# A change to a kernel

A Trainium2 kernel in Tile. Each change is traced through the code before it is run; then its result is given, and at the end why.

## The reference

~~~python
import math
import jax, jax.numpy as jnp
from jax import lax
import numpy as np
D_MODEL = 1024
BATCH = 1
SEQ = 2048
DEPTH = 1
CHUNK = 64
BAND_PREV = 8
BAND = (BAND_PREV + 1) * CHUNK
REL_CLIP = 256
N_REL = REL_CLIP + CHUNK
W_A = D_MODEL // 2
HEAD_A = 64
H_A = W_A // HEAD_A
W_B = D_MODEL // 2
HEAD_B = 64
H_B = W_B // HEAD_B
DECAY_LORA = 64
A_LORA = 64
GATE_LORA = 128
D_FF = 4 * D_MODEL
ATT_COLS = 3 * W_A
RWKV_COLS = 3 * W_B + DECAY_LORA + A_LORA + GATE_LORA
GATE_COLS = 2 * D_MODEL
IN_COLS = ATT_COLS + RWKV_COLS + GATE_COLS
RMS_EPS = 1e-6
GN_EPS = HEAD_B * 1e-5
NEG_INF = -1e30
kernel_name = "chunked_attn_rwkv7_gated_hybrid"
def rms_norm(x, g):
    xf = x.astype(jnp.float32)
    y = xf * lax.rsqrt(jnp.mean(xf * xf, axis=-1, keepdims=True) + RMS_EPS)
    return (y * g.astype(jnp.float32)).astype(x.dtype)
def chunk_band_attention(q, k, v, rel_bias):
    b, s, h, d = q.shape
    nc = s // CHUNK
    qc = q.reshape(b, nc, CHUNK, h, d)
    pad = ((0, 0), (BAND_PREV * CHUNK, 0), (0, 0), (0, 0))
    kp = jnp.pad(k, pad).reshape(b, nc + BAND_PREV, CHUNK, h, d)
    vp = jnp.pad(v, pad).reshape(b, nc + BAND_PREV, CHUNK, h, d)
    kb = jnp.concatenate([kp[:, o:o + nc] for o in range(BAND_PREV + 1)], axis=2)
    vb = jnp.concatenate([vp[:, o:o + nc] for o in range(BAND_PREV + 1)], axis=2)
    scores = jnp.einsum('bnqhd,bnkhd->bnhqk', qc, kb).astype(jnp.float32) * (d ** -0.5)
    qi = jnp.arange(CHUNK)[:, None]
    kj = jnp.arange(BAND)[None, :]
    dist = qi + BAND_PREV * CHUNK - kj
    idx = jnp.clip(dist, -(CHUNK - 1), REL_CLIP) + (CHUNK - 1)
    bias = rel_bias.astype(jnp.float32)[:, idx]
    valid = (jnp.arange(nc)[:, None] - BAND_PREV + kj // CHUNK) >= 0
    scores = jnp.where(valid[None, :, None, None, :], scores + bias[None, None], NEG_INF)
    p = jax.nn.softmax(scores, axis=-1)
    out = jnp.einsum('bnhqk,bnkhd->bnqhd', p.astype(vb.dtype), vb)
    return out.reshape(b, s, h * d)
def rwkv7_time_mix(p, shift_mu, w0, w2, a0, a2, g2, k_k, k_a, r_k, ln_x_w, ln_x_b):
    b, s, _ = p.shape
    prev = jnp.pad(p, ((0, 0), (1, 0), (0, 0)))[:, :-1]
    p = p + (prev - p) * shift_mu
    splits = [W_B, 2 * W_B, 3 * W_B, 3 * W_B + DECAY_LORA, 3 * W_B + DECAY_LORA + A_LORA]
    r, k, v, cw, ca, cg = jnp.split(p, splits, axis=-1)
    w_log = -jax.nn.softplus(-(w0 + jnp.tanh(cw) @ w2)) - 0.5
    decay = jnp.exp(-jnp.exp(w_log.astype(jnp.float32)))
    a = jax.nn.sigmoid(a0 + ca @ a2)
    g = jax.nn.sigmoid(cg) @ g2
    def heads(t):
        return t.reshape(b, s, H_B, HEAD_B).astype(jnp.float32)
    kk = heads(k * k_k)
    kk = kk / jnp.maximum(jnp.sqrt(jnp.sum(kk * kk, axis=-1, keepdims=True)), 1e-12)
    k = k * (1.0 + (a - 1.0) * k_a)
    r_h, k_h, v_h, a_h, w_h = heads(r), heads(k), heads(v), heads(a), heads(decay)
    def step(state, inp):
        r_t, w_t, k_t, v_t, aa_t, bb_t = inp
        sa = jnp.einsum('bhij,bhj->bhi', state, aa_t)
        state = (state * w_t[:, :, None, :] + sa[..., None] * bb_t[:, :, None, :]
                 + v_t[..., None] * k_t[:, :, None, :])
        y = jnp.einsum('bhij,bhj->bhi', state, r_t)
        return state, y
    xs = tuple(jnp.moveaxis(t, 1, 0) for t in (r_h, w_h, k_h, v_h, -kk, kk * a_h))
    init = jnp.zeros((b, H_B, HEAD_B, HEAD_B), jnp.float32)
    _, ys = lax.scan(step, init, xs)
    y = jnp.moveaxis(ys, 0, 1)
    mu = jnp.mean(y, axis=-1, keepdims=True)
    var = jnp.mean(jnp.square(y - mu), axis=-1, keepdims=True)
    yn = (y - mu) * lax.rsqrt(var + GN_EPS)
    gn_w = ln_x_w.reshape(H_B, HEAD_B).astype(jnp.float32)
    gn_b = ln_x_b.reshape(H_B, HEAD_B).astype(jnp.float32)
    yn = yn * gn_w + gn_b
    bonus = jnp.sum(r_h * k_h * r_k.astype(jnp.float32), axis=-1, keepdims=True) * v_h
    out = (yn + bonus) * heads(g)
    return out.reshape(b, s, W_B).astype(p.dtype)
def setup_inputs(seed: int = 0) -> dict:
    key = jax.random.key(seed)
    ks = jax.random.split(key, 24)
    L = DEPTH
    def nrm(k, shape, scale):
        return jax.random.normal(k, shape, jnp.float32) * scale
    return {
        "x": nrm(ks[0], (BATCH, SEQ, D_MODEL), 1.0),
        "pre_mix_g": 1.0 + nrm(ks[1], (L, D_MODEL), 0.05),
        "w_in": nrm(ks[2], (L, D_MODEL, IN_COLS), D_MODEL ** -0.5),
        "gate_bias": nrm(ks[3], (L, GATE_COLS), 0.1),
        "rel_bias": nrm(ks[4], (L, H_A, N_REL), 0.5),
        "shift_mu": jax.random.uniform(ks[5], (L, RWKV_COLS), jnp.float32),
        "w0": jax.random.uniform(ks[6], (L, W_B), jnp.float32, -5.0, 0.5),
        "w2": nrm(ks[7], (L, DECAY_LORA, W_B), 0.1),
        "a0": nrm(ks[8], (L, W_B), 0.1),
        "a2": nrm(ks[9], (L, A_LORA, W_B), A_LORA ** -0.5),
        "g2": nrm(ks[10], (L, GATE_LORA, W_B), GATE_LORA ** -0.5),
        "k_k": 0.85 + nrm(ks[11], (L, W_B), 0.05),
        "k_a": 1.0 + nrm(ks[12], (L, W_B), 0.05),
        "r_k": nrm(ks[13], (L, H_B, HEAD_B), 0.1),
        "ln_x_w": 1.0 + nrm(ks[14], (L, W_B), 0.05),
        "ln_x_b": nrm(ks[15], (L, W_B), 0.05),
        "proj_a": nrm(ks[16], (L, W_A, D_MODEL), W_A ** -0.5),
        "proj_b": nrm(ks[17], (L, W_B, D_MODEL), W_B ** -0.5),
        "w_out": nrm(ks[18], (L, D_MODEL, D_MODEL), D_MODEL ** -0.5),
        "post_mix_g": 1.0 + nrm(ks[19], (L, D_MODEL), 0.05),
        "pre_ffn_g": 1.0 + nrm(ks[20], (L, D_MODEL), 0.05),
        "w_up": nrm(ks[21], (L, D_MODEL, D_FF), D_MODEL ** -0.5),
        "w_down": nrm(ks[22], (L, D_FF, D_MODEL), D_FF ** -0.5),
        "post_ffn_g": 1.0 + nrm(ks[23], (L, D_MODEL), 0.05),
    }
def reference(x, pre_mix_g, w_in, gate_bias, rel_bias, shift_mu, w0, w2, a0, a2, g2,
              k_k, k_a, r_k, ln_x_w, ln_x_b, proj_a, proj_b, w_out, post_mix_g,
              pre_ffn_g, w_up, w_down, post_ffn_g):
    b, s, _ = x.shape
    for l in range(DEPTH):
        h = rms_norm(x, pre_mix_g[l])
        proj = h @ w_in[l]
        p_att = proj[..., :ATT_COLS]
        p_rwkv = proj[..., ATT_COLS:ATT_COLS + RWKV_COLS]
        p_gate = proj[..., ATT_COLS + RWKV_COLS:] + gate_bias[l]
        q, k, v = jnp.split(p_att, 3, axis=-1)
        shp = (b, s, H_A, HEAD_A)
        y_a = chunk_band_attention(q.reshape(shp), k.reshape(shp), v.reshape(shp), rel_bias[l])
        y_b = rwkv7_time_mix(p_rwkv, shift_mu[l], w0[l], w2[l], a0[l], a2[l], g2[l],
                             k_k[l], k_a[l], r_k[l], ln_x_w[l], ln_x_b[l])
        gate_a = jax.nn.sigmoid(p_gate[..., :D_MODEL])
        gate_b = jax.nn.sigmoid(p_gate[..., D_MODEL:])
        merged = gate_a * (y_a @ proj_a[l]) + gate_b * (y_b @ proj_b[l])
        x = x + rms_norm(merged @ w_out[l], post_mix_g[l])
        hf = rms_norm(x, pre_ffn_g[l])
        u = jnp.square(jax.nn.relu(hf @ w_up[l])) @ w_down[l]
        x = x + rms_norm(u, post_ffn_g[l])
    return x
_drawn_inputs = setup_inputs
def setup_inputs(seed=0):
    import zlib
    import numpy as np
    out = dict(_drawn_inputs(seed))
    spreads = {}
    factors = {}
    for name, (base, spread) in spreads.items():
        noise = np.random.default_rng([zlib.crc32(name.encode()), seed]).standard_normal(out[name].shape)
        drawn = base * np.exp(spread * noise) if base else spread * noise
        out[name] = __import__('jax').numpy.asarray(drawn.astype(out[name].dtype))
    for name, factor in factors.items():
        out[name] = (out[name] * factor).astype(out[name].dtype)
    return out
~~~

## The kernel

This version passes the check below. Parts that the changes do not touch are left out, as marked.

~~~python
import math
from contextlib import ExitStack
import concourse.bass as bass
import concourse.tile as tile
from concourse import mybir
from concourse.masks import make_identity
F32 = mybir.dt.float32
BF16 = mybir.dt.bfloat16
F32R = mybir.dt.float32r
AF = mybir.ActivationFunctionType
ALU = mybir.AluOpType
AX = mybir.AxisListType
PSUM = bass.MemoryType.PSUM
DRAM = bass.MemoryType.DRAM
P = 128
D = 1024
KB = D // P
FF = 4096
HW = 512
NP = 4
G = 512
GT = G // P
# ... lines 23 to 34 left out
def advance(steps, n=None):
    while n is None or n > 0:
        if next(steps, steps) is steps:
            return
        n = n and n - 1
class Block:
# ... lines 41 to 44 left out
    def wsplit(self, src, tag, k, n, raw_tag="raw", bufs=2):
# ... lines 46 to 48 left out
        nc.sync.dma_start(raw, src)
# ... lines 50 to 53 left out
    def split(self, hi, lo, src):
        self.nc.scalar.copy(hi, src)
        self.nc.vector.tensor_tensor(lo, src, hi.bitcast(F32), ALU.subtract)
# ... lines 57 to 64 left out
    def dense(self, col):
        wh, wl = self.wsplit(
            self.a["w_in"][:, col : col + P].rearrange("(k p) n -> p k n", p=P), "w", KB, P
        )
        ps = self.pd.tile([P, G], F32, tag="d", name="psd")
        self.mm = self.mm3(ps, [(wh[:, k], wl[:, k], self.h[0][:, k], self.h[1][:, k]) for k in range(KB)])
        return ps
    def rstd(self, pool, ssq, scale, eps, post=None):
        nc = self.nc
        v = pool.tile([P, 1], F32, tag="rs_v", bufs=4, name="rs_v")
        nc.gpsimd.tensor_scalar(v, ssq, scale, eps, ALU.mult, ALU.add)
# ... lines 76 to 82 left out
    def gain(self, pool, src, name, bufs=1):
        t = pool.tile([P, D], F32, tag="gain", bufs=bufs, name=name)
        self.nc.sync.dma_start(t, src[None, :].to_broadcast((P, D)))
        return t
    def transpose_split(self, pt, src, hi, lo, tok):
        nc = self.nc
        for h in range(2):
            ps = pt.tile([P, 4, P], F32, tag="tr", name="pstr")
            for j in range(4):
                k = h * 4 + j
                nc.tensor.transpose(ps[:, j], src[:, k * P : (k + 1) * P], self.ident)
            hv, lv = hi[:, h * 4 : h * 4 + 4, tok], lo[:, h * 4 : h * 4 + 4, tok]
            nc.scalar.copy(hv, ps)
            nc.vector.tensor_tensor(lv, ps, hv.bitcast(F32), ALU.subtract)
    def constants(self, ctx, mixing):
        tc, nc, a = self.tc, self.nc, self.a
        keep = ctx.enter_context(tc.tile_pool(name="const", bufs=1))
        cp = mixing.enter_context(tc.tile_pool(name="mconst", bufs=1, side="right"))
        dp = ctx.enter_context(tc.tile_pool(name="scratch", bufs=1, space=DRAM))
# ... lines 102 to 106 left out
        self.g2c = keep.tile([P, KB], F32, name="g2c")
# ... lines 108 to 119 left out
        nc.vector.scalar_tensor_tensor(
            self.cmat, self.bones, -1.0 / C, self.ident, op0=ALU.mult, op1=ALU.add
# ... lines 122 to 140 left out
        rows = [("gate_bias", 16), ("shift_mu", 14), ("w0", 4), ("a0", 4), ("k_k", 4),
                ("k_a", 4), ("r_k", 4), ("ln_x_w", 4), ("ln_x_b", 4), ("pre_ffn_g", 8)]
        nrow = sum(n for _, n in rows)
# ... lines 144 to 146 left out
        with tc.tile_pool(name="setup", bufs=1, side="right") as sp, \
             tc.tile_pool(name="setup_ps", bufs=1, space=PSUM, side="right") as pp:
            eye = sp.tile([2, 32, 16], F32, name="eye")
# ... lines 150 to 153 left out
            yield
            raw = sp.tile([nrow, P], F32, name="rows")
            at, off = 0, {}
            for name, n in rows:
# ... lines 158 to 161 left out
            for x in ("w2", "a2"):
                raw2.append(sp.tile([P, HW], F32, name="raw2"+x))
# ... lines 164 to 168 left out
            for par in range(2):
# ... lines 170 to 173 left out
                nc.vector.tensor_tensor(
                    self.wl[par][r], raw2[par][r], self.wh[par][r].bitcast(F32), ALU.subtract
                )
            self.build_bias(sp, dp)
            eyeb = sp.tile([2, 512], BF16, name="eyeb")
# ... lines 179 to 188 left out
        def derived(name, src, n, s1, s2=None):
            t = cp.tile([P, n], F32, name=name)
            if s2 is None:
                nc.vector.tensor_scalar(t, src, s1, None, ALU.mult)
            else:
                nc.vector.tensor_scalar(t, src, s1, s2, ALU.mult, ALU.add)
# ... lines 195 to 211 left out
        nc.vector.tensor_copy(self.g2c, view("pre_ffn_g", KB))
# ... lines 213 to 215 left out
        self.x1 = [dp.tile([G, D], F32, name=f"x1_{g}") for g in range(self.NG)]
        self.od = [[dp.tile([P, D], F32, name=f"od{g}_{t}") for t in range(GT)] for g in range(self.NG)]
        self.ht = [dp.tile([P, KB, G], F32, name=f"ht{g}") for g in range(self.NG)]
        self.xd = [[dp.tile([P, 2, G], F32, name=f"xd{q}_{i}") for i in range(FF // P // 4)] for q in range(7)]
        self.wd = [[dp.tile([P, 2, G], F32, name=f"wd{q}_{i}") for i in range(FF // P // 4)] for q in range(4)]
        self.td = [dp.tile([P, 4, KB // 2, G], F32, name=f"td{h}") for h in range(self.NG // 2)]
        self.gd = [dp.tile([P, G], F32, name=f"gd{i}") for i in range(2 * KB)]
        self.md = [dp.tile([P, G], F32, name=f"md{i}") for i in range(KB)]
        self.yd = [dp.tile([P, G], F32, name=f"yd{p}") for p in range(NP)]
        self.bvd = [dp.tile([P, G], F32, name=f"bvd{p}") for p in range(NP)]
    def alloc_h(self):
        hi = self.hp.tile([P, KB, G], F32R, tag="hh", name="hh")
        lo = self.hp.tile([P, KB, G], F32R, tag="hl", name="hl")
        return hi, lo
    def phase_norm(self, g, sp, pt, ahead=2):
        self.h = self.alloc_h()
        gt = self.gain(sp, self.a["pre_mix_g"], "g_pre", ahead if ahead == 2 else 1)
        for t in range(GT):
            x = sp.tile([P, D], F32, tag="x", bufs=ahead, name="x")
            self.nc.sync.dma_start(x, self.a["x"][g * G + t * P : g * G + (t + 1) * P])
            self.norm_tile(sp, pt, x, gt, *self.h, slice(t * P, (t + 1) * P), ahead)
            yield
    def norm_tile(self, sp, pt, x, gt, hi, lo, tok, ahead=2):
        nc = self.nc
        xn = sp.tile([P, D], F32, tag="xn", bufs=ahead, name="xn")
        ssq = sp.tile([P, 1], F32, tag="ssq", bufs=4, name="ssq")
        nc.scalar.activation(xn, x, AF.Square, accum_out=ssq)
        r = self.rstd(sp, ssq, 1.0 / D, RMS_EPS)
        nc.vector.scalar_tensor_tensor(xn, x, r, gt, op0=ALU.mult, op1=ALU.mult)
        self.transpose_split(pt, xn, hi, lo, tok)
    def mix(self, g, blk, out):
# ... lines 247 to 253 left out
        nc.vector.scalar_tensor_tensor(
            out, pr[:, 0:G], self.mu[:, blk : blk + 1], out, op0=ALU.mult, op1=ALU.add
# ... lines 256 to 258 left out
    def lora_wa(self, g):
        nc, lp = self.nc, self.lp
        rows = [slice(0, C), slice(C, P)]
# ... lines 262 to 265 left out
        for par in range(2):
            r, o = rows[par], rows[1 - par]
            t = lp.tile([P, G], F32R, tag="l" + "hl"[par], name="lora")
            nc.scalar.copy(t[r], lw[r])
            nc.vector.tensor_tensor(t[o], lw[r], t[r].bitcast(F32), ALU.subtract)
            self.lo.append(t)
# ... lines 272 to 277 left out
    def lora_g(self, g):
# ... lines 279 to 286 left out
        nc.vector.tensor_scalar(lg, lg, 1.0, 0.5, ALU.add, ALU.mult)
        self.lg = [lp.tile([P, G], F32R, tag="l" + x, name="lora_g") for x in "hl"]
        self.split(*self.lg, lg)
    def rwkv_pre(self, g, p, rp, NA, between=lambda: None):
# ... lines 291 to 307 left out
        nc.vector.tensor_scalar(tw, tw, -0.5 * DEC, -0.5 * DEC, ALU.mult, ALU.add)
        cum = tw
        nc.vector.tensor_tensor_scan(cum, self.reset, tw, 0.0, op0=ALU.mult, op1=ALU.add)
# ... lines 311 to 357 left out
        nc.vector.scalar_tensor_tensor(ta, ta, 1.0, k, op0=ALU.add, op1=ALU.mult)
# ... lines 359 to 379 left out
        for h in range(2):
            src = psv[h * C : h * C + C]
            nc.scalar.copy(SVv[C:P, h, :, 0], src[:, :, 0:C])
            nc.scalar.copy(SVv[0:C, h, :, 1], src[:, :, C:P])
# ... lines 384 to 400 left out
        for h in range(2):
            cs = slice(h * 4, h * 4 + 4)
            both = [self.pa.tile([P, 4, P], F32, tag="a", name="ps_A") for _ in range(2)]
            for j in range(4):
                c = h * 4 + j
                for par, psA in enumerate(both):
# ... lines 407 to 412 left out
            for par, psA in enumerate(both):
# ... lines 414 to 426 left out
    def rwkv_inverse(self, NA, rp):
# ... lines 428 to 435 left out
        for s in range(31):
# ... lines 437 to 444 left out
            nc.vector.tensor_tensor(X[:, s + 1 : 32, 0:m], X[:, s + 1 : 32, 0:m], t, ALU.add)
            yield
# ... lines 447 to 478 left out
    def rwkv_trans(self, p, R):
        nc, xp = self.nc, self.xp
        AR, SV, XT, BR = (R[x] for x in ("AR", "SV", "XT", "BR"))
        rows = [slice(0, C), slice(C, P)]
        halves = [slice(0, 4), slice(4, 8)]
        WA = xp.tile([P, NC, 2, C], F32, tag="WA", bufs=1, name="WA")
        for h, cs in enumerate(halves):
# ... lines 486 to 488 left out
            for par in range(2):
                nc.scalar.copy(WA[rows[par], cs, 0], ps[rows[par], :, par * C : par * C + C])
        ps = self.pa.tile([P, NC, C], F32, tag="a", name="ps_w")
        for c in range(NC):
            for par in range(2):
                ow = rows[1 - par]
                nc.tensor.matmul(ps[rows[par], c], AR[ow, c, par], SV[ow, c, par], start=True, stop=True)
        nc.scalar.copy(WA[:, :, 1], ps)
        yield
        GT = xp.tile([P, NC, C], F32, tag="GT", bufs=1, name="GT")
        for h, cs in enumerate(halves):
            ps = self.pa.tile([P, 4, 2, C], F32, tag="a", name="ps_ug")
            for j in range(4):
                c = h * 4 + j
                for par in range(2):
                    nc.tensor.matmul(ps[rows[par], j], XT[rows[par], c], WA[rows[par], c], start=True, stop=True)
            nc.scalar.copy(GT[:, cs], ps[:, :, 0])
            for par in range(2):
                nc.scalar.copy(SV[rows[par], cs, par], ps[rows[par], :, 1])
        yield
        TQ = xp.tile([P, NC, 2, C], F32, tag="TQ", name="TQ")
        for h, cs in enumerate(halves):
            ps = self.pa.tile([P, 4, 2, C], F32, tag="a", name="ps_tq")
            for j in range(4):
                c = h * 4 + j
                for par in range(2):
                    nc.tensor.matmul(
                        ps[rows[par], j], GT[rows[par], c], BR[rows[par], c, par], start=True, stop=True
                    )
            nc.vector.tensor_tensor(
                TQ[:, cs, 0], ps[:, :, 0], self.id64[:, None, :].to_broadcast((P, 4, C)), ALU.add
            )
            nc.vector.tensor_tensor(TQ[:, cs, 1], ps[:, :, 1], AR[:, cs, 2], ALU.add)
        yield
# ... lines 523 to 525 left out
        for c in range(NC):
            for par in range(2):
                nc.tensor.matmul(ps[rows[par], c], BR[:, c, par, 0], SV[:, c, par], start=True, stop=True)
        nc.vector.tensor_tensor(S0, ps, R["gC"][:, :, None].to_broadcast((P, NC, C)), ALU.mult)
        for c in range(NC):
            for par in range(2):
                nc.tensor.matmul(Y[rows[par], c], BR[:, c, par, 1], SV[:, c, par], start=c == 0, stop=False)
        R["TQ"], R["S0"] = TQ, S0
        R["ST"] = xp.tile([P, NC - 1, C], F32, tag="ST", name="ST")
    def rwkv_chunk(self, p, c, R):
# ... lines 536 to 539 left out
        rows = [slice(0, C), slice(C, P)]
        for r in rows:
            nc.tensor.matmul(ps[r], TQ[r, c, 0], S[r], start=True, stop=True)
        for r in rows:
            nc.tensor.matmul(Y[r, c], TQ[r, c, 1], S[r], start=False, stop=c == NC - 1)
        nc.vector.scalar_tensor_tensor(
            ST[:, c] if c < NC - 1 else self.st[p], ps, R["gC"][:, c : c + 1], R["S0"][:, c],
            op0=ALU.mult, op1=ALU.add,
        )
    def rwkv_post(self, p, R):
# ... lines 550 to 553 left out
        yq = self.tmp("yq").rearrange("p (c t) -> p c t", t=C)
        nc.scalar.activation(yq, Y, AF.Square)
        var = self.sp.tile([P, NC], F32, tag="var", bufs=2, name="var")
        nc.vector.tensor_reduce(var, yq, AX.X, ALU.add)
        nc.gpsimd.tensor_scalar(var, var, 1.0 / C, GN_EPS, ALU.mult, ALU.add)
        rs = self.sp.tile([P, NC], F32, tag="grs", bufs=2, name="grs")
        nc.gpsimd.tensor_tensor(rs, var, self.nhalf, ALU.pow)
        yn = self.tmp("yn").rearrange("p (c t) -> p c t", t=C)
        nc.vector.tensor_tensor(yn, Y, rs[:, :, None].to_broadcast((P, NC, C)), ALU.mult)
        yield
        yf = self.tmp("yf")
        yf3 = yf.rearrange("p (c t) -> p c t", t=C)
        for h in range(2):
            ps = self.pr.tile([C, 4, P], F32, tag="wus", name="ps_yt")
            for j in range(4):
                nc.tensor.transpose(ps[:, j], yn[:, h * 4 + j], self.ident)
            cs = slice(h * 4, h * 4 + 4)
            nc.scalar.activation(
                yf3[0:C, cs], ps[:, :, 0:C], AF.Identity, scale=self.gw[0:C, col], bias=self.gb[0:C, col]
            )
            nc.scalar.activation(
                yf3[C:P, cs], ps[:, :, C:P], AF.Identity, scale=self.gwo[:, col], bias=self.gbo[:, col]
# ... lines 576 to 582 stand in the diff
        nc.gpsimd.dma_start(self.yd[p], yf)
    def gate(self, i):
        nc = self.nc
        ps = self.dense(GATE0 + i * P)
# ... lines 587 to 593 stand in the diff
                return ctx.enter_context(tc.tile_pool(name=name, bufs=bufs, reuse_waits="tile", **kw))
            rp = pool("rw", 3)
            self.tp = pool("rwt", 9)
            self.ip = pool("rwi", 1)
            self.xp = pool("rwx", 2)
            self.lp = pool("rwl", 1)
            self.sp = pool("rws", 2)
            self.pa = pool("rwpa", 2, space=PSUM)
            self.pr = pool("rwpr", 2, space=PSUM)
            self.py = pool("rwpy", 2, space=PSUM)
            def pairs():
                return self.ip.tile([P, 2, NC, C], F32, tag="NA", name="NA")
            gates = iter(range(2 * KB))
            def gate(n=1):
                for i in range(n):
                    i = next(gates, None)
                    if i is not None:
                        self.gate(i)
            def places(plan, act):
                it = iter(plan)
                return lambda: act(next(it, 0))
            def rec_of(NA, Rs, b):
                self.rwkv_blocks(NA, Rs)
                yield
                for q in range(2):
                    yield from self.rwkv_trans(2 * b + q, Rs[q])
                    yield
                yield from self.recurrence(b, Rs)
            self.lora_wa(g)
            NA = pairs()
# ... lines 624 to 626 left out
            for _ in range(2):
                advance(inv, 8)
                gate()
            advance(inv, 6)
            self.lora_g(g)
            advance(inv)
            gate()
            rec = rec_of(NA, Rs, 0)
            NA = pairs()
            between = places(STEPS, lambda n: advance(rec, n))
            nxt = [self.rwkv_pre(g, 2 + q, rp, NA, between) for q in range(2)]
            inv = self.rwkv_inverse(NA, rp)
            for n in (1, 4):
                advance(rec, n)
                gate()
            advance(rec)
            post = [self.rwkv_post(q, Rs[q]) for q in range(2)]
            for p in post:
                advance(p, 1)
            for _ in range(3):
                advance(inv, 8)
                gate()
            advance(inv)
            for p in post:
# ... lines 651 to 669 stand in the diff
                self.rwkv_chunk(2 * b + q, c, Rs[q])
            yield
    def att_pair(self, g, p, beside):
        nc, ap = self.nc, self.ap
        rows = [slice(0, C), slice(C, P)]
        first, lastg = g == 0, g == self.NG - 1
        KK = ap.tile([P, 2, 2, G], F32R, tag="KK", name="KK")
        VV = ap.tile([P, 2, GT, 2, 2, C], F32R, tag="VV", name="VV")
        if not first:
            nc.sync.dma_start(KK[:, :, 0].bitcast(F32), self.kc[p])
            nc.sync.dma_start(VV[:, 0].bitcast(F32), self.vc[p])
        ps = self.dense(ATT0 + p * P)
        QA = ap.tile([P, 2, G], F32R, tag="QA", name="QA")
        QB = ap.tile([P, 2, G], F32R, tag="QB", name="QB")
        for par in range(2):
            rw, ow = rows[par], rows[1 - par]
            nc.scalar.activation(QA[rw, par], ps[rw], AF.Copy, scale=-0.125)
            nc.scalar.activation(QB[ow, par], ps[rw], AF.Copy, scale=-0.125)
            for dst in (QB[rw, par], QA[ow, par]):
                nc.vector.scalar_tensor_tensor(
                    dst, ps[rw], -0.125, QA[rw, par].bitcast(F32), op0=ALU.mult, op1=ALU.subtract
                )
        ps = self.dense(ATT0 + HW + p * P)
        for par in range(2):
            rw, ow = rows[par], rows[1 - par]
            nc.scalar.copy(KK[rw, par, 1], ps[rw])
            nc.vector.tensor_tensor(KK[ow, par, 1], ps[rw], KK[rw, par, 1].bitcast(F32), ALU.subtract)
# ... lines 697 to 703 left out
        for t in range(GT):
            nc.scalar.copy(VV[:, 1, t, :, 0], pv4[:, t])
            nc.vector.tensor_tensor(VV[:, 1, t, :, 1], pv4[:, t], VV[:, 1, t, :, 0].bitcast(F32), ALU.subtract)
# ... lines 707 to 710 left out
        advance(beside, 1)
# ... lines 712 to 714 left out
        for par in range(2):
# ... lines 716 to 718 left out
            for half in range(2):
                PTh, PTl = self.pts[self.npt % 2]
                self.npt += 1
                for b in range(2):
                    qb = half * 2 + b
# ... lines 724 to 730 left out
                    for lo_, w in ((0, h1), (h1, n - h1)):
                        if not w:
                            continue
                        for i, q in enumerate((QA, QB)):
# ... lines 735 to 740 left out
                    nc.vector.tensor_tensor_reduce(
                        sc[:, 0:n], bias[:, s0:640], pss[:, c0 : c0 + n], 1.0, 3.0e38,
                        ALU.add, ALU.min, mn,
# ... lines 744 to 756 left out
                    nc.vector.tensor_tensor(lv, pst[:, 0:nk], hv.bitcast(F32), ALU.subtract)
                kts = [kt for kt in range(6) if not first or half * 2 + kt >= GT]
                terms = [(x, kt) for x in (PTh, PTl) for kt in kts]
                for i, (x, kt) in enumerate(terms):
                    kb = half * 2 + kt
                    st = VV[:, kb // GT, kb % GT, par].rearrange("p s d -> p (s d)")
                    nc.tensor.matmul(pv[:, half], st, x[:, kt], start=i == 0, stop=i == len(terms) - 1)
# ... lines 764 to 766 left out
            nc.vector.tensor_tensor(ya[rows[par]], pvf[0:C], y2, ALU.add)
            if par == 0:
                advance(beside, 1)
    def finish(self, p):
# ... lines 771 to 773 left out
        ya, sm = self.unscaled.pop(p)
# ... lines 775 to 784 left out
    def build_bias(self, sp, dp):
# ... lines 786 to 788 left out
        ext = sp.tile([8, 768], F32, name="ext")
# ... lines 790 to 798 left out
    def load_bias(self, h):
        nc = self.nc
        t = self.ap.tile([P, 640], F32, tag="bias", name="bias")
        rows = self.skew[h][0 : P * 768].rearrange("(q m) -> q m", m=768)
        nc.sync.dma_start(t, rows[:, 127 : 127 + 640])
# ... lines 804 to 806 left out
    def phase_attention(self, g):
        tc, nc = self.tc, self.nc
        self.yctx = ExitStack()
        yp = self.yctx.enter_context(tc.tile_pool(name="ya", bufs=1, side="right", reuse_waits="tile"))
        self.ya = self.alloc_y(yp)
        self.bp = self.yctx.enter_context(tc.tile_pool(name="br", bufs=2, side="right", reuse_waits="tile"))
        with ExitStack() as ctx:
            e = ctx.enter_context
            self.ap = e(tc.tile_pool(name="at", bufs=2, reuse_waits="tile"))
            pp = e(tc.tile_pool(name="atp", bufs=1, reuse_waits="tile"))
            self.psc = e(tc.tile_pool(name="atps", bufs=1, space=PSUM, reuse_waits="tile"))
            self.pt = e(tc.tile_pool(name="atpt", bufs=1, space=PSUM, reuse_waits="tile"))
            self.pv = e(tc.tile_pool(name="atpv", bufs=2, space=PSUM, reuse_waits="tile"))
            self.pts, self.npt = [], 0
            for i in range(2):
# ... lines 822 to 825 left out
                self.pts.append(t)
# ... lines 827 to 831 left out
            )
            self.unscaled = {}
            beside = iter(())
            if g:
                beside = self.residual(
                    g - 1, pp, lambda: self.pd.tile([P, 4, P], F32, tag="d", name="ps_ht")
                )
            for p in range(NP):
                self.att_pair(g, p, beside)
            y = self.load_y()
            self.finish(NP - 1)
            for i in range(KB):
                nc.gpsimd.dma_start(self.md[i], self.branch(y, 1, i))
    def alloc_y(self, yp):
        return [yp.tile([P, NP, G], F32R, tag="y" + x, bufs=1, name="y" + x) for x in "hl"]
    def load_y(self):
        nc, ap = self.nc, self.ap
        hi, lo = [ap.tile([P, NP, G], F32R, tag=t, name="y" + x) for t, x in (("KK", "h"), ("VV", "l"))]
        for p in range(NP):
            y = ap.tile([P, G], F32, tag="y", bufs=1, name="yraw")
            nc.sync.dma_start(y, self.yd[p])
            self.split(hi[:, p], lo[:, p], y)
# ... lines 854 to 860 stand in the diff
        ps = self.pd.tile([P, G], F32, tag="d", name="ps_p")
        self.mm3(ps, [(wh[:, k], wl[:, k], y[0][:, k], y[1][:, k]) for k in range(NP)])
        nc.vector.scalar_tensor_tensor(t, t, 1.0, ps, op0=ALU.add, op1=ALU.mult)
        return t
    def phase_merge(self, g, o, sp, between):
        tc, nc, a = self.tc, self.nc, self.a
        with ExitStack() as ctx:
            e = ctx.enter_context
            cp = e(tc.tile_pool(name="mgc", bufs=1, reuse_waits="tile"))
            po = e(tc.tile_pool(name="mgpo", bufs=4, space=PSUM, reuse_waits="tile"))
            mh = cp.tile([P, KB, G], F32R, name="mh")
            ml = cp.tile([P, KB, G], F32R, name="ml")
            gp = self.gain(sp, a["post_mix_g"], "g_post", 2)
            for i in range(KB):
                mb = self.bp.tile([P, G], F32, tag="mb", bufs=3, name="mb")
                nc.sync.dma_start(mb, self.md[i])
                t = self.branch(self.ya, 0, i)
                nc.vector.tensor_tensor(t, t, mb, ALU.add)
                self.split(mh[:, i], ml[:, i], t)
            self.yctx.close()
            for n in range(2):
                ps = [po.tile([P, 512], F32, tag="o", name="ps_o") for _ in range(GT)]
                for k in range(KB):
                    wh, wl = self.wsplit(a["w_out"][k * P : (k + 1) * P, None, n * 512 : (n + 1) * 512], "w", 1, 512)
                    for t in range(GT):
                        ts = slice(t * P, (t + 1) * P)
                        for j, (l, r) in enumerate(((mh, wh), (mh, wl), (ml, wh))):
                            nc.tensor.matmul(
                                ps[t], l[:, k, ts], r[:, 0], start=k == 0 and j == 0, stop=k == KB - 1 and j == 2
                            )
                    if n == 1 and k % 2 == 0:
                        advance(between, 1)
                ns = slice(n * 512, (n + 1) * 512)
                for t in range(GT):
                    sq = sp.tile([P, 512], F32, tag="sqo", name="sqo")
                    nc.scalar.activation(sq, ps[t], AF.Square, accum_out=self.ssq[:, g, t, n : n + 1])
                    nc.vector.tensor_tensor(o[t][:, ns], ps[t], gp[:, ns], ALU.mult)
            advance(between)
    def residual(self, g, mp, bank):
        nc = self.nc
        for t in range(GT):
            ts = slice(t * P, (t + 1) * P)
            o = mp.tile([P, D], F32, tag="oq", bufs=1, name="o_prev")
            nc.sync.dma_start(o, self.od[g][t])
            x = mp.tile([P, D], F32, tag="xr", bufs=1, name="xr")
            nc.sync.dma_start(x, self.a["x"][g * G + t * P : g * G + (t + 1) * P])
            s = self.ssq[:, g, t]
            nc.gpsimd.tensor_tensor(s[:, 0:1], s[:, 0:1], s[:, 1:2], ALU.add)
            r = self.rstd(mp, s[:, 0:1], 0.25 / D, RMS_EPS, post=0.5)
            nc.vector.scalar_tensor_tensor(x, o, r, x, op0=ALU.mult, op1=ALU.add)
            nc.gpsimd.dma_start(self.x1[g][ts], x)
            ssq = mp.tile([P, 1], F32, tag="ssqo", bufs=4, name="ssq2")
            nc.scalar.activation(o, x, AF.Square, accum_out=ssq)
            r = self.rstd(mp, ssq, 1.0 / D, RMS_EPS)
            nc.scalar.activation(o, x, AF.Copy, scale=r)
            yield
            for h in range(2):
                ps = bank()
# ... lines 919 to 961 stand in the diff
    def first_half(self, g, bp):
        bh, bl = self.b1 = [bp.tile([P, KB, G], F32R, tag="b" + x, name="b" + x) for x in "hl"]
        for k in range(0, KB, 2):
            ks = slice(k, k + 2)
            self.nc.sync.dma_start(bl[:, ks].bitcast(F32), self.ht[g][:, ks])
            self.split_here(bh[:, ks], bl[:, ks])
            yield
    def phase_up(self, half, zp, rp, cb, pn, early):
        tc, nc, a = self.tc, self.nc, self.a
        KH = KB // 2
        lo4, hi4 = slice(0, KH), slice(KH, KB)
        with ExitStack() as ctx:
# ... lines 974 to 980 stand in the diff
            X = zp.tile([P, 7, G], F32, tag="z", name="X")
            T = {
                n: [tb.tile([P, KH, G], F32R, name=n + x) for x in "hl"] for n in ("t4", "b22", "t2", "t3", "t1")
            }
            def operands():
                td, g1 = self.td[half], self.ht[2 * half + 1]
                for n, src in (
                    ("t2", td[:, 3]), ("t3", td[:, 1]), ("t1", td[:, 0]), ("b22", g1[:, hi4]), ("t4", td[:, 2])
                ):
                    h, l = T[n]
                    for k in (0, 2):
                        ks = slice(k, k + 2)
                        nc.sync.dma_start(l[:, ks].bitcast(F32), src[:, ks])
                        self.split_here(h[:, ks], l[:, ks])
                        yield
            def product(l, r, pool, tag):
                ps = pool.tile([P, G], F32, tag=tag, name="ps_u")
                self.mm3(ps, [(l[0][:, k], l[1][:, k], r[0][:, k], r[1][:, k]) for k in range(KH)])
                return ps
            def load(fb):
                raw = rp.tile([P, KB, P], F32, tag="raw", name="wraw")
                nc.sync.dma_start(raw, a["w_up"][:, fb * P : (fb + 1) * P].rearrange("(k p) n -> p k n", p=P))
                return raw
            def parts(src, tag, n):
                hl = [sp.tile([P, n, P], F32R, tag=tag + x, name=tag + x) for x in "hl"]
                self.split(*hl, src)
                return [[x[:, i : i + KH] for x in hl] for i in range(0, n, KH)]
            def hidden(dst, src, x):
                nc.vector.tensor_tensor(dst, src, x, ALU.add)
                nc.scalar.activation(dst, dst, AF.Relu)
                nc.scalar.activation(dst, dst, AF.Square)
            def keep(q, i, src):
                nc.gpsimd.dma_start(self.xd[q][i // 2][:, i % 2], src)
            def first(i, src):
                x = cb.tile([P, G], F32, tag="c", name="x11")
                hidden(x, src, product(A12, B21, self.pd, "d"))
                keep(0, i, x)
                return x
            def sums(i, x):
                for o, l, r, op in ((3, X[:, 2], X[:, 1], ALU.add), (4, X[:, 3], x, ALU.subtract),
                                    (5, x, X[:, 2], ALU.subtract), (6, X[:, 0], X[:, 4], ALU.subtract)):
                    nc.vector.tensor_tensor(X[:, o], l, r, op)
                    keep(o, i, X[:, o])
            ops = operands()
            for i in range(early):
                A11, A12 = parts(load(2 * i), ("a1", "s12", "s3")[i % 3], KB)
                nc.scalar.copy(z[:, i], product(A11, B11, self.pd, "d"))
                first(i, z[:, i])
                advance(ops, 1 + i % 2)
            advance(ops)
            last = None
            for i in range(FF // P // 2):
                raw0, raw1 = load(2 * i), load(2 * i + 1)
# ... lines 1034 to 1037 left out
                if i >= early:
                    A11, A12 = parts(raw0, "a1", KB)
                s12 = up.tile([P, KB, P], F32, tag="s1", name="s12")
                s4 = up.tile([P, KH, P], F32, tag="s4", name="s4")
                nc.vector.tensor_tensor(s12[:, lo4], a21, a22, ALU.add)
                nc.vector.tensor_tensor(s12[:, hi4], s12[:, lo4], a11, ALU.subtract)
                S1, S2 = parts(s12, "s12", KB)
                nc.vector.tensor_tensor(a21, a11, a21, ALU.subtract)
                S3, A22 = parts(raw1, "s3", KB)
                nc.vector.tensor_tensor(s4, a12, s12[:, hi4], ALU.subtract)
                (S4,) = parts(s4, "s4", KH)
# ... lines 1049 to 1056 left out
                nc.vector.tensor_tensor(q, p1, product(S2, T["t2"], pn, "dn"), ALU.add)
                if last is not None:
                    sums(*last)
                nc.vector.tensor_tensor(w, q, product(S3, T["t3"], pn, "dn"), ALU.add)
# ... lines 1061 to 1063 left out
                nc.vector.tensor_tensor(q, q, ps, ALU.add)
# ... lines 1065 to 1068 left out
            sums(*last)
    def phase_down(self, half, zp, rp, cb, pn, beside_of):
        tc, nc, a = self.tc, self.nc, self.a
        NT, NF = 2 * GT, FF // P
        gs = (2 * half, 2 * half + 1)
        with ExitStack() as ctx:
            e = ctx.enter_context
            cp = e(tc.tile_pool(name="ffu", bufs=1, reuse_waits="tile"))
            bp = e(tc.tile_pool(name="ffb", bufs=2, side="right", reuse_waits="tile"))
            ring = e(tc.tile_pool(name="ring", bufs=2, side="right", reuse_waits="tile"))
            op = e(tc.tile_pool(name="ffo", bufs=2, side="right", reuse_waits="tile"))
            pt = e(tc.tile_pool(name="ffp", bufs=2, space=PSUM, reuse_waits="tile"))
            u = [cp.tile([P, D], F32, name=f"u{t}") for t in range(NT)]
            beside = beside_of(bp, pt)
            c0, c1 = slice(0, G), slice(G, D)
            wrows = a["w_down"].rearrange("(i j p) n -> j p i n", j=2, p=P)
# ... lines 1085 to 1089 left out
            def operands(s):
# ... lines 1091 to 1095 left out
                if isinstance(w, int):
                    nc.sync.dma_start(wr, self.wd[w][f])
# ... lines 1098 to 1106 left out
            def down(ps, t, ops, start, stop):
                n, end = 0, 6 * len(ops) - 1
                sl = slice(t * P, (t + 1) * P)
                for o in ops:
# ... lines 1111 to 1116 left out
            def gather(q, t, ps):
# ... lines 1118 to 1121 left out
                for dst, src in {
# ... lines 1123 to 1125 left out
                }[q]:
                    nc.vector.tensor_tensor(dst, src, ps, ALU.add)
            def final(t):
                th = t // GT
                g, ts = gs[th], slice((t % GT) * P, (t % GT + 1) * P)
                x = op.tile([P, D], F32, tag="x", name="x1r")
                nc.sync.dma_start(x, self.x1[g][ts])
                ssq = op.tile([P, 2], F32, tag="ssq", bufs=4, name="ssqu")
                for n in (1, 0):
# ... lines 1135 to 1138 left out
                    yield
                nc.gpsimd.tensor_tensor(ssq[:, 0:1], ssq[:, 0:1], ssq[:, 1:2], ALU.add)
                r = self.rstd(op, ssq[:, 0:1], 1.0 / D, RMS_EPS)
                for n in range(2):
                    ns = slice(n * G, (n + 1) * G)
                    nc.vector.scalar_tensor_tensor(
                        u[t][:, ns], u[t][:, ns], r, x[:, ns], op0=ALU.mult, op1=ALU.add
                    )
                nc.sync.dma_start(self.out[g * G + ts.start : g * G + ts.stop], u[t])
                yield
            NS = len(steps)
            held = [operands(0), operands(1)]
            ends = [final(t) for t in range(NT)]
            gt = None
            for s, (q, x, w, f) in enumerate(steps):
                if s + 2 < NS:
                    held.append(operands(s + 2))
                if f == 0:
                    ps = [bank() for t in range(GT)]
                if f < NF // 4 - 2:
                    o = [held.pop(0)]
                elif f == NF // 4 - 1:
                    o = [held.pop(0), held.pop(0)]
# ... lines 1162 to 1165 left out
                for t in range(GT):
                    down(ps[t], t, o, f == 0, f == NF // 4 - 1)
                    if f == NF // 4 - 1:
                        gather(q, t, ps[t])
                        if q == "4":
                            advance(ends[GT + t])
                        elif q == "3":
                            advance(ends[t], 1)
                        elif q == "2":
                            advance(ends[t])
                if f % 3 == 1 or f == NF // 4 - 1:
                    advance(beside, 1)
            advance(beside)
    def run(self):
        tc, e = self.tc, None
        with ExitStack() as ctx, ExitStack() as mixing:
            e = mixing.enter_context
            consts = self.constants(ctx, mixing)
            advance(consts, 1)
            self.pd = ctx.enter_context(tc.tile_pool(name="pd", bufs=2, space=PSUM))
            self.wp = e(tc.tile_pool(name="w", bufs=2))
            self.hp = e(tc.tile_pool(name="h", bufs=1))
            with tc.tile_pool(name="p0", bufs=2, reuse_waits="tile") as sp, \
                 tc.tile_pool(name="p0p", bufs=2, space=PSUM, reuse_waits="tile") as pt:
                advance(self.phase_norm(0, sp, pt, GT))
            advance(consts)
            sums = self.all_combinations()
            for g in range(self.NG):
                self.phase_rwkv(g, sums)
                self.phase_attention(g)
# ... lines 1196 to 1202 stand in the diff
            mixing.close()
            e = ctx.enter_context
            zp = e(tc.tile_pool(name="z", bufs=2, reuse_waits="tile"))
            bp = e(tc.tile_pool(name="b", bufs=1, reuse_waits="tile"))
            rp = e(tc.tile_pool(name="raw", bufs=4, side="right", reuse_waits="tile"))
            cb = e(tc.tile_pool(name="cb", bufs=3, side="right", reuse_waits="tile"))
            pn = e(tc.tile_pool(name="ffpd", bufs=4, space=PSUM, reuse_waits="tile"))
# ... lines 1210 to 1216 stand in the diff
            self.phase_down(0, zp, rp, cb, pn, beside)
            self.phase_up(1, zp, rp, cb, pn, 8)
            self.phase_down(1, zp, rp, cb, pn, lambda op, pt: iter(()))
_INS = [
    "x", "pre_mix_g", "w_in", "gate_bias", "rel_rev", "shift_mu", "w0", "w2", "a0", "a2", "g2",
    "k_k", "k_a", "r_k", "ln_x_w", "ln_x_b", "proj_a", "proj_b", "w_out", "post_mix_g",
    "pre_ffn_g", "w_up", "w_down", "post_ffn_g",
]
def layout(inputs):
    import numpy as np
    got = {}
    for name in _INS:
        v = np.asarray(inputs["rel_bias" if name == "rel_rev" else name])[0]
        if name == "rel_rev":
            v = v[:, ::-1]
        if name == "r_k":
            v = v.reshape(-1)
        got[name] = np.ascontiguousarray(v)
    return got
def kernel(**inputs):
    import concourse.bacc as bacc
    from concourse.bass_utils import run_bass_kernel_spmd
# ... lines 1239 to 1249 left out
~~~

## The check

Each version is built for the chip and then run in the instruction-level simulator with its race detector on. The run must end, and the outputs must be finite and agree with the reference within bounds. A version can fail by a data race, a semaphore race, a deadlock, NaN or inf, wrong values, a read of memory that it has not written, or a refusal by the build. The simulator fills memory that was never written with NaN and refuses most reads of bytes that still belong to an earlier tile. Tile gives a tile its slot at its first write; tiles of one tag take their slots in the order in which the code first writes them, while other ready work may be reordered; a deadlock over slots is found when the kernel is built. The race detector takes semaphore waits and drains, with what follows from them, as order. Queue order serves between TensorE's matmuls and transposes, except in the row-tile case below; on another engine it does not order a compute instruction's write after an earlier compute instruction's read, whatever the distance. It also counts as data races, when nothing orders them, two engines on one PSUM bank and 32-partition quadrant, reads included; two matmuls from different row tiles of one tiling mode into one bank and quadrant; and two Pool instructions in which different Q7 cores both read or both write the same 16 partitions, the cores being counted from each operand's start partition. A wait on an engine's compute instruction covers its earlier compute instructions. Most reads of SBUF or PSUM bytes last written under another tensor's name are refused, padding included.

## Change 1, to the kernel above

~~~diff
--- before.py
+++ after.py
@@ -576,7 +576,7 @@
             )
         bv = self.tmp("bv")
         nc.sync.dma_start(bv, self.bvd[p])
-        nc.vector.tensor_tensor(yf, yf, bv, ALU.add)
+        self.tc.keep_in_program_order(nc.vector.tensor_tensor(yf, yf, bv, ALU.add))
         ps = self.py.tile([P, G], F32, tag="y", name="ps_g")
         self.mm3(ps, [(*(x[:, pc] for x in self.g2), *self.lg)])
         nc.vector.tensor_tensor(yf, yf, ps, ALU.mult)
@@ -587,7 +587,7 @@
         t = self.sp.tile([P, G], F32, tag="gate", bufs=2, name="gate")
         nc.scalar.activation(t, ps, AF.Tanh, scale=0.5, bias=self.hgb[:, i : i + 1])
         nc.scalar.dma_start(self.gd[i], t)
-    def phase_rwkv(self, g, beside):
+    def phase_rwkv(self, g, quads):
         tc = self.tc
         with ExitStack() as ctx:
             def pool(name, bufs, **kw):
@@ -651,19 +651,25 @@
                 advance(p)
             gate()
             rec = rec_of(NA, nxt, 1)
-            for n in (4, 6, None):
-                advance(rec, n)
+            sums = self.in_turn(quads, 5)
+            advance(sums, 1)
+            for n in (4, 6, 9):
+                for _ in range(n):
+                    advance(rec, 1)
+                    advance(sums, 1)
                 gate()
-                advance(beside, 1)
+            advance(rec)
             for _ in range(2):
                 gate()
-                advance(beside, 1)
+                advance(sums, 2)
             post = [self.rwkv_post(2 + q, nxt[q]) for q in range(2)]
             for p in post:
                 advance(p, 1)
             gate(2 * KB)
             for p in post:
+                advance(sums, 2)
                 advance(p)
+            advance(sums)
     def recurrence(self, b, Rs):
         for c in range(NC):
             for q in range(2):
@@ -854,7 +860,7 @@
         return hi, lo
     def branch(self, y, br, i):
         nc, mp = self.nc, self.bp
-        t = mp.tile([P, G], F32, tag="th", bufs=4, name="th")
+        t = mp.tile([P, G], F32, tag="th", bufs=3, name="th")
         nc.sync.dma_start(t, self.gd[br * KB + i])
         w = self.a[("proj_a", "proj_b")[br]][:, i * P : (i + 1) * P]
         wh, wl = self.wsplit(w.rearrange("(k p) n -> p k n", p=P), "w", NP, P)
@@ -919,43 +925,63 @@
                 for j in range(4):
                     k = h * 4 + j
                     nc.tensor.transpose(ps[:, j], o[:, k * P : (k + 1) * P], self.ident)
-                f = mp.tile([P, 4, P], F32, tag="hf", bufs=1, name="hf")
+                f = mp.tile([P, 4, P], F32, tag="hf", bufs=2, name="hf")
                 g2 = self.g2c[:, h * 4 : h * 4 + 4, None].to_broadcast((P, 4, P))
                 nc.vector.tensor_tensor(f, ps, g2, ALU.mult)
                 nc.gpsimd.dma_start(self.ht[g][:, h * 4 : h * 4 + 4, ts], f)
             yield
-    def combine(self, b):
-        for o, x, y in ((0, 1, 0), (1, 3, 1), (3, 3, 0), (2, 2, 3)):
-            self.nc.vector.tensor_tensor(b[o], b[x], b[y], ALU.subtract)
+    def combine(self, b, load, store):
+        nc = self.nc
+        for i in range(4):
+            load(i, b[i])
+        yield
+        for n, (o, x, y) in enumerate(((0, 1, 0), (1, 3, 1), (3, 3, 0), (2, 2, 3))):
+            self.tc.keep_in_program_order(nc.vector.tensor_tensor(b[o], b[x], b[y], ALU.subtract))
+            if n < 3:
+                yield
+        for i in range(4):
+            store(i, b[i])
+        yield
+    def combinations(self, half, quad):
+        dma = self.nc.gpsimd.dma_start
+        KH = KB // 2
+        g0, g1 = (self.ht[2 * half + i] for i in range(2))
+        for k in range(KH):
+            src = (g0[:, k], g1[:, k], g0[:, KH + k], g1[:, KH + k])
+            yield self.combine(
+                quad(), lambda i, t: dma(t, src[i]), lambda i, t: dma(self.td[half][:, i, k], t)
+            )
+    def down_combinations(self, quad):
+        dma = self.nc.gpsimd.dma_start
+        rows = self.a["w_down"].rearrange("(i j p) (h n) -> i j h p n", j=2, p=P, h=2)
+        for i in range(FF // P // 2):
+            yield self.combine(
+                quad(), lambda c, t: dma(t, rows[i, c // 2, c % 2]), lambda c, t: dma(self.wd[c][i // 2][:, i % 2], t)
+            )
     def all_combinations(self):
         def quad():
             return [self.tmp("cmb") for _ in range(4)]
-        yield from self.down_combinations(range(FF // P // 2), quad)
-        yield from self.combinations(0, quad, self.nc.gpsimd)
-    def combinations(self, half, quad, queue):
-        nc = self.nc
-        KH = KB // 2
-        g0, g1 = (self.ht[2 * half + i] for i in range(2))
-        for k in range(KH):
-            b = quad()
-            for i, src in enumerate((g0[:, k], g1[:, k], g0[:, KH + k], g1[:, KH + k])):
-                nc.sync.dma_start(b[i], src)
-            self.combine(b)
-            for i in range(4):
-                queue.dma_start(self.td[half][:, i, k], b[i])
-            yield
-    def down_combinations(self, pairs, quad):
-        nc = self.nc
-        for i in pairs:
-            b = quad()
-            for j in range(2):
-                f = 2 * i + j
-                for h in range(2):
-                    nc.sync.dma_start(b[2 * j + h], self.a["w_down"][f * P : (f + 1) * P, h * G : (h + 1) * G])
-            self.combine(b)
-            for q in range(4):
-                nc.gpsimd.dma_start(self.wd[q][i // 2][:, i % 2], b[q])
-            yield
+        yield from self.down_combinations(quad)
+        yield from self.combinations(0, quad)
+    def in_turn(self, quads, n):
+        held = []
+        def load():
+            nonlocal n
+            if n:
+                n -= 1
+                held.append(next(quads))
+                advance(held[-1], 1)
+        load()
+        load()
+        yield
+        yield
+        yield
+        while held:
+            q = held.pop(0)
+            for _ in range(4):
+                advance(q, 1)
+                yield
+            load()
     def split_here(self, hi, lo):
         self.nc.scalar.copy(hi, lo.bitcast(F32))
         self.nc.vector.tensor_tensor(lo, lo.bitcast(F32), hi.bitcast(F32), ALU.subtract)
@@ -974,7 +1000,7 @@
             e = ctx.enter_context
             tb = e(tc.tile_pool(name="ht", bufs=1, reuse_waits="tile"))
             up = e(tc.tile_pool(name="up", bufs=1, reuse_waits="tile"))
-            sp = e(tc.tile_pool(name="ops", bufs=1, reuse_waits="tile"))
+            sp = e(tc.tile_pool(name="ops", bufs=1, side="right", reuse_waits="tile"))
             bh, bl = self.b1
             B11, B21 = (bh[:, lo4], bl[:, lo4]), (bh[:, hi4], bl[:, hi4])
             z = zp.tile([P, early, G], F32, tag="z", name="z")
@@ -1196,7 +1222,8 @@
                 with ExitStack() as c:
                     sp = c.enter_context(tc.tile_pool(name="p0", bufs=2, reuse_waits="tile"))
                     pt = c.enter_context(tc.tile_pool(name="p0p", bufs=2, space=PSUM, reuse_waits="tile"))
-                    o = [sp.tile([P, D], F32, tag="o", bufs=GT, name=f"o{t}") for t in range(GT)]
+                    op = c.enter_context(tc.tile_pool(name="mo", bufs=1, reuse_waits="tile"))
+                    o = [op.tile([P, D], F32, name=f"o{t}") for t in range(GT)]
                     self.phase_merge(g, o, sp, self.phase_norm(g + 1, sp, pt) if g + 1 < self.NG else iter(()))
                     for t in range(GT):
                         self.nc.gpsimd.dma_start(self.od[g][t], o[t])
@@ -1210,7 +1237,11 @@
             self.nbank = 0
             def beside(op, pt):
                 yield from self.residual(3, op, lambda: pt.tile([P, 4, P], F32, tag="tr", name="ps_ht"))
-                yield from self.combinations(1, lambda: [op.tile([P, G], F32, tag=f"cmb{i}", bufs=1, name="cmb") for i in range(4)], self.nc.gpsimd)
+                for q in self.combinations(1, lambda: [op.tile([P, G], F32, tag=f"cmb{i}", bufs=1, name="cmb") for i in range(4)]):
+                    advance(q, 1)
+                    yield
+                    advance(q)
+                    yield
                 yield from self.first_half(2, bp)
             advance(self.first_half(0, bp))
             self.phase_up(0, zp, rp, cb, pn, 8)
~~~

### Trace

1. The hunks in diff order.
 - `rwkv_post`: the add of `bv` into `yf` is wrapped in `keep_in_program_order`.
 - `phase_rwkv` signature: `beside` becomes `quads`.
 - `phase_rwkv` tail: `sums = self.in_turn(quads, 5)` is stepped beside `rec`, the gates and the posts; tag of the `tmp` tiles in the pool `rwt` (9).
 - `branch`: tag `th` goes from 4 to 3 slots.
 - `residual`: tag `hf` goes from 1 to 2 slots of 4*128*4 = 2048 bytes.
 - `combine` becomes a generator with `load` and `store` callables; `combinations` and `down_combinations` yield such generators; loads move from the sync queue to gpsimd; targets are `self.td` and `self.wd` in DRAM.
 - `in_turn`: new, holds two quads at a time.
 - `phase_up`: pool `ops` moves to the right side.
 - `run`: the `o` tiles move to the pool `mo`; `beside` steps each `combine` in two parts.

2. Wrapped add: same operands, `yf`, `bv` in SBUF on VectorE, legal. The wrapper constrains scheduling only by its name; its body is not printed. The values do not change.

3. Step counts in `phase_rwkv`. `in_turn` yields 3 times, then 4 per quad: 3 + 5*4 = 23. The code advances 1, then 4 + 6 + 9 = 19, then 2*2 = 4, in total 24. All five quads are therefore through before the posts start; the later `advance(sums, 2)` calls do nothing. `rec` yields 1 + 2*4 + 8 = 17 times, within the 19, and `advance(rec)` ends it.

4. One quad in `combine`: first advance runs four loads; advances two to four run the subtractions n = 0, 1, 2; advance five runs n = 3 and the four stores. `in_turn` gives one advance in `load()` and four in its loop, so the stores of a quad are issued at the loop's last advance. Subtraction order with b0..b3: b0 = b1-b0, b1 = b3-b1, b3 = b3-b0, b2 = b2-b3, the same as before.

5. Slots: do two held quads starve the tag? Two quads are 8 tiles; the third quad's tiles follow the first quad's stores in code order. Releases of the first quad depend on its own subtractions and stores. The posts, with `yq`, `yn`, `yf`, `bv`, come after all quads. The printed lines show no cycle; the body of `tmp` and some `rwkv_blocks` lines are left out.

6. Which quads belong to which group? `all_combinations` gives 16 from `down_combinations` (FF // P // 2 = 16) and 4 from `combinations(0, quad)`, 20 in all, five for each of four groups. Group 3 takes down i = 15 and k = 0..3. `self.ht[0]` and `self.ht[1]` are written by `residual` in the attention phases of groups 1 and 2, before group 3's loads.

7. Which address does a store use? The stores are `lambda c, t: dma(self.wd[c][i // 2][:, i % 2], t)`. `i` is the loop variable of the `down_combinations` frame, read when the lambda is called, not when it is made. Is the frame still at the same `i` at that moment? `in_turn` calls `next(quads)` for the second quad before it stores the first.
 Group 0 by hand:
 - `load()`: quad A, i = 0; its loads run at once, with `rows[0, ...]`, right.
 - `load()`: quad B, `next(quads)` resumes the frame, i = 1; loads right.
 - A's stores: i is 1, so A goes to `self.wd[c][0][:, 1]`.
 - `load()`: C, i = 2. B's stores go to i = 2, `self.wd[c][1][:, 0]`.
 - D loaded, i = 3; C stores to 3. E loaded, i = 4; D stores to 4.
 - `n` is 0, nothing is loaded; E stores to 4 over D.
 Stored places are 1, 2, 3, 4, 4. Place 0, `self.wd[c][0][:, 0]`, receives nothing.

8. Later groups. Group 1 holds i = 5..9 and stores to 6, 7, 8, 9, 9; place 5 is missed. Group 2 likewise misses 10. Group 3: A is i = 15; fetching B ends the `down_combinations` loop with i left at 15, so A lands right. B is k = 0, and its store `dma(self.td[half][:, i, k], t)` runs after C was fetched, so k = 1. C goes to 2, D to 3, E to 3. `self.td[0][:, :, 0]` is written by nobody.

9. Does another line write those bytes? The only writers of `td` and `wd` printed are these lambdas. `combinations(1, ...)` in `beside` writes `self.td[1]`, and there `advance(q)` finishes each quad before the next is fetched, so half 1 is right. The constants only allocate the DRAM tiles.

10. Are the missed bytes read? In `phase_up(0, ...)`, `operands` reads `("t2", td[:, 3])` and then `nc.sync.dma_start(l[:, ks].bitcast(F32), src[:, ks])` with ks = 0:2, which includes k = 0. That is an unwritten row for each of `t2`, `t3`, `t1` and `t4`. It happens on every schedule. In `phase_down`, `nc.sync.dma_start(wr, self.wd[w][f])` reads whole `[P, 2, G]` tiles, with place 0 of `wd[.][0]` unwritten as well. The simulator fills never-written bytes with NaN.

11. Remaining places. `th` at 3 slots: one `t` is live per `branch` until its split or its DMA, so no wait closes on itself in the printed lines. `hf` adds 2 KiB per pool and `th` gives 2 KiB back beside attention. `ops` keeps its size on the other side, with lifetime within the phase's ExitStack. `mo` holds GT tiles of one slot each, the same bytes as `bufs=GT`. Loads on gpsimd are plain copies, which the Trainium skill's DMA page allows on SWDGE. No other failure is established.

12. Weighing. The displaced stores are certain: the late-read `k` leaves `self.td[0][:, :, 0]` unwritten, and `phase_up(0)` reads it first. NaN on the way and wrong values elsewhere follow from the same fault but come after that read. The forecast is a read of never-written memory, with NaN as the next likeliest label.

Verdict before the run: it reads memory that it has not written, or goes out of bounds (chance of passing: 3 in 100).

### Result

The version produced NaN or inf.

~~~text
NonfiniteError: td0_435 has 65536 nan elements, 50%
~~~

## Trying a fix

Steps 7, 8 and 10 found it. `td0_435` is `self.td[0]`: the `t2` read with `ks` = 0:2 spans 128 * 2 * 512 = 131072 elements, and the unwritten k = 0 row is 65536 of them, the 50%. Each store must keep its own `k` or `i`.

~~~diff
--- before.py
+++ after.py
@@ -950,5 +950,5 @@
             src = (g0[:, k], g1[:, k], g0[:, KH + k], g1[:, KH + k])
             yield self.combine(
-                quad(), lambda i, t: dma(t, src[i]), lambda i, t: dma(self.td[half][:, i, k], t)
+                quad(), lambda i, t: dma(t, src[i]), lambda i, t, k=k: dma(self.td[half][:, i, k], t)
             )
     def down_combinations(self, quad):
@@ -957,5 +957,5 @@
         for i in range(FF // P // 2):
             yield self.combine(
-                quad(), lambda c, t: dma(t, rows[i, c // 2, c % 2]), lambda c, t: dma(self.wd[c][i // 2][:, i % 2], t)
+                quad(), lambda c, t: dma(t, rows[i, c // 2, c % 2]), lambda c, t, i=i: dma(self.wd[c][i // 2][:, i % 2], t)
             )
     def all_combinations(self):
~~~

The default arguments fix `k` and `i` when each store lambda is made, so all four rows of `self.td[0]` and all sixteen places of `self.wd` are written once. The loads run before the next fetch and already use the right index. Tiles, slots and instruction counts stay as they were in a version that was built. What remains is a fault in `phase_down` or its `beside` work, later than the first NaN; the printed lines show none. Chance of passing: 90 in 100.

The patched version passed the check.

The run confirms that binding `k` and `i` in the two store lambdas is enough for the check; the patched version was not run on a chip. It cures the fault: every quad is stored at its own place, and no wait or order is added. Nothing of the change is given up, the two quads held by `in_turn` included. The two bindings were not tested apart. The load lambdas need none, since they run before the next fetch.

## Why change 1 failed

Python decides the case: a lambda reads a variable of its enclosing frame when it is called, and a default argument when it is made. Before the change, each quad was stored before its generator's `yield`, so the index could not move. A chip would be harmed too, by the code: the places that no store reaches keep whatever DRAM held. Not run on a chip.

The trace in hindsight. Steps 7, 8 and 10 decided it and hold. The kind named was an unwritten read; the result is NaN, which step 12 put second.

Step 12 is false in "come after that read", as far as NaN goes: the message counts NaN in half of the elements that the loaded `td` slice has, so it is most likely reported at that read.

The recounts hold: 24 advances against 23 yields, 17 for `rec` in the printed lines, and 20 quads. Step 3 is false in "`advance(rec)` ends it": by its own count of 17 yields, the 18th of the 19 single advances ends `rec`, and `advance(rec)` does nothing. Step 5 rested on the left-out body of `tmp`, and step 2 on the unprinted `keep_in_program_order`. The patched version settles both, and the doubts of step 11, for the simulator.

To carry over. When inline work in a loop becomes a deferred generator or lambda, check for each loop variable when it is read, and whether the consumer fetches the next item before the deferred store of the previous one runs.
